# A change to a kernel

A Trainium2 kernel in Tile for eight cores. Each change is traced through the code before it is run; then its result is given, and at the end why.

## The inputs

From the reference program:

~~~python
D_MODEL = 1024
BATCH = 1
SEQ = 2048
DEPTH = 1
CHUNK = 64
WINDOW = 128
WINDOW_CHUNKS = WINDOW // CHUNK
N_Q_HEADS = 8
N_KV_HEADS = 2
Q_PER_KV = N_Q_HEADS // N_KV_HEADS
HEAD_DIM = 64
ATTN_WIDTH = N_Q_HEADS * HEAD_DIM
KV_WIDTH = N_KV_HEADS * HEAD_DIM
SSM_WIDTH = D_MODEL // 2
SSM_GROUP = 16
SSM_GROUPS = SSM_WIDTH // SSM_GROUP
SSM_STATE = 64
DT_MIN = 1e-3
DT_MAX = 1e-1
N_BRANCHES = 2
IN_WIDTH = ATTN_WIDTH + 2 * KV_WIDTH + SSM_WIDTH + N_BRANCHES * D_MODEL
D_FF = 2816
CONV_WIDTH = 3
REL_BUCKETS = 32
REL_MAX_DIST = 128
RMS_EPS = 1e-6
NEG_INF = -1e30
kernel_name = "hybrid_swa_sink_s5_convffn_block"
~~~

The reference program's inputs, by name, type and shape, before any split over the cores:

~~~text
x: bfloat16 [1, 2048, 1024]
w_in: bfloat16 [1, 1024, 3328]
attn_sinks: bfloat16 [1, 8]
w_attn_branch: bfloat16 [1, 512, 1024]
lam_re: bfloat16 [1, 32, 64]
lam_im: bfloat16 [1, 32, 64]
log_dt: bfloat16 [1, 32]
ssm_b_re: bfloat16 [1, 32, 64, 16]
ssm_b_im: bfloat16 [1, 32, 64, 16]
ssm_c_re: bfloat16 [1, 32, 16, 64]
ssm_c_im: bfloat16 [1, 32, 16, 64]
ssm_d: bfloat16 [1, 512]
w_glu: bfloat16 [1, 512, 512]
b_glu: bfloat16 [1, 512]
w_ssm_branch: bfloat16 [1, 512, 1024]
w_out: bfloat16 [1, 1024, 1024]
rel_bias: bfloat16 [32, 8]
norm_mix: bfloat16 [1, 1024]
norm_ffn: bfloat16 [1, 1024]
w_up: bfloat16 [1, 1024, 5632]
conv_w: bfloat16 [1, 3, 5632]
conv_b: bfloat16 [1, 5632]
w_down: bfloat16 [1, 2816, 1024]
norm_final: bfloat16 [1024]
~~~

## The kernel

This version passes the check below. Parts that the changes do not touch are left out, as marked.

~~~python
import math
import ml_dtypes
import numpy as np
import concourse.bass as bass
from concourse import mybir
from concourse import replica_groups as rgp
from concourse.libnrt import CoreAddress
ALL = ("core_a", "core_b", "hbm")
BF = mybir.dt.bfloat16
F32 = mybir.dt.float32
ALU = mybir.AluOpType
ACT = mybir.ActivationFunctionType
AX = mybir.AxisListType
ET = mybir.EngineType
D = 1024
KT = 8
TOK = 256
DFF = 2816
FT = 22
EPS = 1e-6
NEG = -1e30
T = 8
NCH = 256
GROUP = [list(range(8))]
# ... lines 25 to 45 left out
def _bc(ap, axis, n):
    a = ap.unsqueeze(axis)
    shape = list(a.shape)
    shape[axis] = n
    return a.broadcast_to(shape)
def kernel(tc, ins, outs):
    nc = tc.nc
    out = outs[0]
    A = {k: ins[k][tuple(slice(None) for _ in ins[k].shape)] for k in ins}
    dve, act, pool_e, pe = nc.vector, nc.scalar, nc.gpsimd, nc.tensor
# ... lines 56 to 67 left out
    ptab_t = nc.inline_tensor(ptab.astype(bfn), name="c_ptab")
    bias_dram = nc.dram_tensor("bias_scratch", [128, 8, 320], BF)
    from contextlib import ExitStack
    with ExitStack() as es:
        cp = es.enter_context(tc.sbuf_pool(name="cp", bufs=1))
        wp = es.enter_context(tc.sbuf_pool(name="wp", bufs=15))
        mixer = es.enter_context(ExitStack())
        mp = mixer.enter_context(tc.sbuf_pool(name="mp", bufs=1))
        cur = [mixer.enter_context(tc.sbuf_pool(name="mk", bufs=2))]
        ps = es.enter_context(tc.psum_pool(name="ps", bufs=8))
        es.enter_context(nc.allow_non_contiguous_dma("small parameter loads"))
        def sb(name, shape, dt=F32):
            return cp.tile(shape, dt, name=name)
        def mb(name, shape, dt=F32):
            return mp.tile(shape, dt, name=name)
        def pst(shape, dt=F32, name="pt"):
            return ps.tile(shape, dt, name=name, tag="ps")
# ... lines 85 to 91 stand in the diff
        cst_t = sb("cst_t", [128, 128 + NCH + 320], BF)
        ident = cst_t[:, 0:128]
        iota = cst_t[:, 128 : 128 + NCH]
        onehot = cst_t[0:32, 128 + NCH :]
        vec_n = mb("vec_n", [8, 128], BF)
        vec_m = mb("vec_m", [12, 128], BF)
        nc.sync.dma_start(out=x_sb[:, 0, :], in_=xv[:, 0, :])
        nc.scalar.dma_start(out=cst_t[:], in_=ctab_t[:, :])
        nc.sync.dma_start(out=x_sb[:, 1, :], in_=xv[:, 1, :])
# ... lines 101 to 108 stand in the diff
        dve.memset(ca[:], 0.0)
        lall = mb("lall", [128, 8, 64], BF)
# ... lines 111 to 119 stand in the diff
            nc.sync.dma_start(out=w[:].rearrange("p (k n) -> p k n", k=k), in_=view)
            return w[:].rearrange("p (k n) -> p k n", k=k)
        win_v = A["w_in"][0].rearrange("(k p) n -> p k n", p=128)
        def win_chunk(c):
            return wchunk(win_v[:, :, c * 256 : (c + 1) * 256])
# ... lines 125 to 145 stand in the diff
            v = A[nm][0].rearrange("g c p -> (g c) p")
            for dup in range(2):
                nc.sync.dma_start(out=c2[:, j, dup, :], in_=v)
        dsk = mb("dsk", [64, 1], BF)
        nc.sync.dma_start(out=dsk[:], in_=A["ssm_d"].rearrange("o c -> c o"))
        sink_b = mb("sink_b", [128, 8], BF)
        nc.sync.dma_start(out=sink_b[:], in_=A["attn_sinks"][0:1, :].broadcast_to([128, 8]))
        w_g = [win_chunk(5 + i) for i in range(8)]
        nc.sync.dma_start(out=vec_m[0:8, :], in_=A["norm_ffn"].rearrange("o (k p) -> (o k) p", p=128))
        nc.sync.dma_start(out=vec_m[8:12, :], in_=A["b_glu"].rearrange("o (k p) -> (o k) p", p=128))
        def rows_chunks(name, n_rows):
            v = A[name][0].rearrange("(k p) n -> p k n", p=128)
            return [wchunk(v[:, 2 * i : 2 * i + 2, :]) for i in range(n_rows // 256)]
        wab_v = A["w_attn_branch"][0].rearrange("(kv m d) n -> kv d m n", kv=2, d=64)
        w_ab = []
        for i in range(2):
# ... lines 162 to 164 left out
                nc.sync.dma_start(out=wv[64 * kv : 64 * kv + 64], in_=wab_v[kv][:, 2 * i : 2 * i + 2, :])
            w_ab.append(wv)
        w_glu = wchunk(A["w_glu"][0].rearrange("(k p) n -> p k n", p=128))
        w_sb = rows_chunks("w_ssm_branch", 512)
        w_o = rows_chunks("w_out", 1024)
        cv_n = sb("cv_n", [44, 4, 128], BF)
        nc.sync.dma_start(out=cv_n[:, 0:3, :], in_=A["conv_w"][0].rearrange("j (k p) -> k j p", p=128))
        nc.sync.dma_start(out=cv_n[:, 3, :], in_=A["conv_b"].rearrange("o (k p) -> (o k) p", p=128))
        wup_v = A["w_up"][0].rearrange("(k p) n -> p k n", p=128)
        w_up = []
        for c in range(11):
            wv = wchunk(wup_v[:, :, c * 256 : (c + 1) * 256])
            wg = wchunk(wup_v[:, :, DFF + c * 256 : DFF + (c + 1) * 256])
            w_up.append((wv, wg))
        nfin = sb("nfin", [128, D], BF)
        nc.sync.dma_start(out=nfin[:], in_=A["norm_final"].unsqueeze(0).broadcast_to([128, D]))
        w_dn = rows_chunks("w_down", DFF)
        def rstd_of(ss, ss_b, name):
            r = sb(name, [128, 1])
            dve.tensor_scalar(r[:], ss, ss_b, D * EPS, ALU.add, ALU.add)
            pool_e.tensor_tensor(r[:], r[:], mhalf[:], ALU.pow)
            return r
        xps = [pst([128, 4, TOK], BF) for _ in range(2)]
        for t in range(2):
            for k in range(KT):
                pe.transpose(xps[k // 4][:, k % 4, t * 128 : (t + 1) * 128], x_sb[:, t, k * 128 : (k + 1) * 128], ident)
            if t == 0:
                vps = pst([128, 8], BF)
# ... lines 193 to 200 stand in the diff
        act.activation(jn0[:, 0:512], x_sb[:, 1, 0:512], ACT.Square, accum_out=ss[:, 2:3])
        dve.scalar_tensor_tensor(
# ... lines 203 to 233 stand in the diff
        act.activation(dt[:], ldt[:], ACT.Exp)
        xr = mb("xr", [128, 2])
# ... lines 236 to 240 left out
        dve.tensor_tensor(xr[:], lam_re[:], dt[:], ALU.mult)
        dve.scalar_tensor_tensor(phi[:], lam_im[:], 1.0 / (2.0 * math.pi), dt[:], ALU.mult, ALU.mult)
        kx = mb("kx", [128, 2, NP])
        kc = mb("kc", [128, 2, 2, NP])
        for a in range(2):
# ... lines 246 to 271 stand in the diff
        dve.tensor_scalar(rr[:], rot[:, 0], MAGIC, MAGIC, ALU.add, ALU.subtract)
# ... lines 273 to 280 stand in the diff
            ups = [pst([128, TOK]) for _ in range(2)]
            for k in range(KT):
                for j in range(2):
                    pe.matmul(ups[j][:], w_u[i][:, k, j * 128 : j * 128 + 128], hT[:, k, :], start=k == 0, stop=k == KT - 1)
            for j in range(2):
                m = 2 * i + j
                for hf in range(2):
# ... lines 288 to 306 stand in the diff
        shf = mb("shf", [128, 2])
        act.activation(shf[:], phi[:], ACT.Sin, scale=TWO_PI / 2)
        act.activation(ES, ES, ACT.Sin, scale=TWO_PI)
        act.activation(EC, EC, ACT.Sin, scale=-TWO_PI, bias=qpi[:])
        qT = mb("qT", [128, 2, 4, TOK], BF)
        w_qp = wk([128, 4096], BF, "a8", 1)[:].rearrange("p (k m kv d) -> p k m kv d", k=KT, m=4, kv=2)
# ... lines 313 to 318 left out
        def q_mm(m):
            p = pst([128, TOK])
            for j in range(2 * KT):
                k = j % KT
                src = (xh, xl)[j // KT]
                lw = w_qp[:, k, m].rearrange("p kv d -> p (kv d)")
                pe.matmul(p[:], lw, src[:, k, :], start=j == 0, stop=j == 2 * KT - 1)
            qf = wk([128, TOK], F32, "qf", 2)
            dve.scalar_tensor_tensor(qf[:], p[:], 0.125, rrow[:], ALU.mult, ALU.mult)
            act.activation(qT[:, 0, m, :], qf[:], ACT.Copy)
            pool_e.tensor_tensor(qT[:, 1, m, :], qf[:], qT[:, 0, m, :], ALU.subtract)
        kk = mb("kk", [128, 2, 64 + TOK], BF)
        k_mm(1)
        kf = wk([128, TOK], F32, "qf", 2)
# ... lines 333 to 338 stand in the diff
            st = dict(start=k == 0, stop=k == KT - 1)
            pe.matmul(p[0:64, 2, :], hT[:, k, 192:256], w_kv[:, k, 128:256], **st)
        for k in range(KT):
            st = dict(start=k == 0, stop=k == KT - 1)
            pe.matmul(p[:, 1, :], hT[:, k, 64:192], w_kv[:, k, 128:256], **st)
        for k in range(KT):
            st = dict(start=k == 0, stop=k == KT - 1)
            pe.matmul(p[64:128, 0, :], hT[:, k, 0:64], w_kv[:, k, 128:256], **st)
        act.activation(v_sb[0:64, 2, :], p[0:64, 2, :], ACT.Copy)
        act.activation(v_sb[:, 1, :], p[:, 1, :], ACT.Copy)
        act.activation(v_sb[64:128, 0, :], p[64:128, 0, :], ACT.Copy)
        k_send = mb("k_send", [128, 2, 64], BF)
# ... lines 351 to 365 stand in the diff
        dve.reciprocal(e1[:], e1[:])
        dve.scalar_tensor_tensor(em[:], th[:], 2.0, e1[:], ALU.mult, ALU.mult)
        dve.scalar_tensor_tensor(e1[:], mag[:, :, 1], 1.0, em[:], ALU.subtract, ALU.subtract)
        dve.scalar_tensor_tensor(e1[:], xr[:], 1.0, e1[:], ALU.is_gt, ALU.mult)
        dve.tensor_tensor(em[:], em[:], e1[:], ALU.add)
# ... lines 371 to 378 stand in the diff
        dve.tensor_tensor(nr[:], nr[:], t2[:], ALU.add)
        ni = pw[:, 1, :, 1]
        cf = mb("cf", [128, 2, 2])
        dve.tensor_tensor(cf[:, 0], nr[:], lr[:], ALU.mult)
        dve.tensor_tensor(t2[:], ni, li[:], ALU.mult)
        dve.tensor_tensor(cf[:, 1], ni, lr[:], ALU.mult)
        dve.tensor_tensor(t3[:], nr[:], li[:], ALU.mult)
        dve.tensor_tensor(cf[:, 0], cf[:, 0], t2[:], ALU.add)
# ... lines 387 to 403 stand in the diff
                q1 = wk(o, F32, tag + "1", 1)
                for a in range(2):
                    eng.tensor_tensor(q0[:, a], a0[a], b0[a], ALU.mult)
                    eng.tensor_tensor(q1[:, a], a1[a], b1[a], ALU.mult)
                for a in range(2):
                    for b in range(2):
                        P = slice(64 * b, 64 * b + 64)
                        dst = write(ri, a, b)
                        if ri == 0:
# ... lines 413 to 464 stand in the diff
                tp = pst([128, 4, 128], BF)
                for k in range(4):
                    pe.transpose(tp[:, k, :], gx[:, ri, a, 2 * k : 2 * k + 2, :].rearrange("p l c -> p (l c)"), ident)
                if ri == 0:
# ... lines 469 to 493 stand in the diff
        esk = mb("esk", [128, 2, 8])
        pbs = {}
        def att_logits(t):
            ls = wk([128, KT * TOK], F32, "xg", 1)[:, 0:1536].rearrange("p (h k) -> p h k", h=8)
            tq = slice(t * 128, (t + 1) * 128)
            tk = slice(t * 128, t * 128 + 192)
            for mh in range(2):
                lg = [pst([128, 2, 192]) for _ in range(2)]
                for mi in range(2):
                    m = 2 * mh + mi
                    for n, (qi, ki) in enumerate(((0, 0), (1, 0), (0, 1))):
                        for kv in range(2):
                            R = slice(64 * kv, 64 * kv + 64)
# ... lines 507 to 519 left out
            for h_ in range(8):
                act.activation(
                    pb[:, h_, :], ls[:, h_, :], ACT.Exp, bias=mx[:, t, h_ : h_ + 1],
                    accum_out=sm[:, t, h_ : h_ + 1],
# ... lines 524 to 526 left out
        def att_out(t):
# ... lines 528 to 543 left out
            for m in range(4):
                for kv in range(2):
# ... lines 546 to 548 left out
                    pe.matmul(oo, v_sb[:, t, C], pt1[:, h_, :], start=True, stop=False)
                    pe.matmul(oo, v_sb[0:64, t + 1, C], pt2[:, h_, :], start=False, stop=True)
            dve.tensor_copy(attnT[:, :, t * 128 : (t + 1) * 128], o[:])
        gates = wk([128, 4096], BF, "a8", 1)[:].rearrange("p (m t) -> p m t", m=16)
        def gate(m):
            p = pst([128, TOK])
            w = w_g[m // 2]
# ... lines 556 to 561 stand in the diff
        tmp2 = mb("rtmp2", [128, 2, NCH])
        gr = mb("gr", [128, 2, NCH])
        gi = mb("gi", [128, 2, NCH])
        dve.tensor_tensor(wr[:], Sr, EC, ALU.mult)
        dve.tensor_tensor(tmp[:], Si, ES, ALU.mult)
        dve.tensor_tensor(wi[:], Si, EC, ALU.mult)
# ... lines 568 to 575 stand in the diff
            dve.tensor_tensor_scan(gr[:, a, :], r8, wr[:, a, :], 0.0, ALU.mult, ALU.add)
            dve.tensor_tensor_scan(gi[:, a, :], r8, wi[:, a, :], 0.0, ALU.mult, ALU.add)
        pool_e.tensor_tensor(wr[:], gi[:], EC, ALU.mult)
        pool_e.tensor_tensor(wi[:], gr[:], ES, ALU.mult)
# ... lines 580 to 590 stand in the diff
        for a in range(2):
            for ri in range(2):
                pe.matmul(lp[:], gx[:, ri, a, 0, :], ca[:, ri, a, 0:T, :].rearrange("p l c -> p (l c)"), start=n == 0, stop=n == 3)
# ... lines 594 to 596 left out
        dve.scalar_tensor_tensor(lall[0:64, 1, :], ident[0:64, 0:64], dskf[:], lp[:, 0:64], ALU.mult, ALU.add)
        dve.scalar_tensor_tensor(lall[64:128, 0, :], ident[0:64, 0:64], dskf[:], lp[:, 0:64], ALU.mult, ALU.add)
# ... lines 599 to 605 stand in the diff
        y_recv = mb("y_recv", [128, 8, 32, 4], BF)
        ysv = y_send.rearrange("p r c t -> p (r c) t")
        for tau in range(4):
            p = pst([128, NCH])
# ... lines 610 to 624 left out
            act.activation(ysv[:, :, tau], p[:], ACT.Gelu_apprx_tanh)
        with tc.collective(replica_groups=GROUP, shared_outs=[y_recv[:]], sems=1) as cc:
            (s,) = cc.sems
            inc = cc.remote_dma_broadcast_einops(
                y_recv[:].rearrange("p r c t -> p r (c t)"),
                y_send.rearrange("p r c t -> p r (c t)"),
# ... lines 631 to 644 stand in the diff
            for k in range(4):
                pe.matmul(p[:], w_ab[k // 2][:, k % 2, m * 128 : (m + 1) * 128], attnT[:, k, :], start=k == 0, stop=k == 3)
            dve.scalar_tensor_tensor(m1[:, m, :], gates[:, m, :], 1.0, p[:], ALU.add, ALU.mult)
        y2 = mb("y2", [128, 4, TOK], BF)
# ... lines 649 to 665 left out
        mixT = wk([128, KT, TOK], BF, "a4", 1)
        for m in range(8):
            p = pst([128, TOK])
            for k in range(4):
                pe.matmul(p[:], w_sb[k // 2][:, k % 2, m * 128 : (m + 1) * 128], yb[:, k, :], start=k == 0, stop=k == 3)
            m2 = wk([128, TOK], BF, "m2", 2)
            dve.scalar_tensor_tensor(m2[:], gates[:, 8 + m, :], 1.0, p[:], ALU.add, ALU.mult)
            dve.tensor_tensor(mixT[:, m, :], m1[:, m, :], m2[:], ALU.add)
        x2 = sb("x2", [128, 2, D])
# ... lines 675 to 747 stand in the diff
        ov = out[0].rearrange("(r t p) d -> p t r d", t=2, p=128)
        for t in range(2):
            x3 = wk([128, D], F32, "x3", 1)
            for hf in range(2):
                p = pst([128, 512])
                for i in range(FT):
# ... lines 754 to 757 left out
                S = slice(hf * 512, (hf + 1) * 512)
                dve.tensor_tensor(x3[:, S], p[:], x2[:, t, S], ALU.add)
            ss = sb(f"ss3{t}", [128, 1])
            jn = wk([128, D], BF, f"junk{t}", 1)
# ... lines 762 to 767 left out
            with tc.collective(replica_groups=GROUP, shared_outs=[rec], sems=1, alternate_barrier_sems=True) as cc:
                (s,) = cc.sems
                for arm in tc.SwitchCoreId([mybir.EngineType.Pool], n=128):
# ... lines 771 to 773 left out
                    if rank == 0:
                        cc.wait_entry_barrier(synchronizes=[rec])
# ... lines 776 to 779 left out
                        cc.wait_inc(s, tot, acquire=[rec])
                    else:
                        sp = rgp.logical_to_physical_core_id(arm.logical, 0)
                        to = CoreAddress.from_physical(tp_)
                        cc.remote_dma(
                            rec[:, rank, :], o_sb[:], remote_sem=s, pid=to.pnc, routing_id=to.rid,
# ... lines 786 to 789 left out
~~~

## The check

Each version is built for the chip and then run in the instruction-level simulator with its race detector on. The run must end, and the outputs must be finite and agree with the reference within bounds. A version can fail by a data race, a semaphore race, a deadlock, NaN or inf, wrong values, a read of memory that it has not written, or a refusal by the build. The simulator fills memory that was never written with NaN and refuses most reads of bytes that still belong to an earlier tile. Tile gives a tile its slot at its first write; tiles of one tag take their slots in the order in which the code first writes them, while other ready work may be reordered; a deadlock over slots is found when the kernel is built. The race detector takes semaphore waits and drains, with what follows from them, as order. Queue order serves between TensorE's matmuls and transposes, except in the row-tile case below; on another engine it does not order a compute instruction's write after an earlier compute instruction's read, whatever the distance. It also counts as data races, when nothing orders them, two engines on one PSUM bank and 32-partition quadrant, reads included; two matmuls from different row tiles of one tiling mode into one bank and quadrant; and two Pool instructions in which different Q7 cores both read or both write the same 16 partitions, the cores being counted from each operand's start partition. A wait on an engine's compute instruction covers its earlier compute instructions. Most reads of SBUF or PSUM bytes last written under another tensor's name are refused, padding included.

## Change 1, to the kernel above

~~~diff
--- before.py
+++ after.py
@@ -85,7 +85,7 @@
         def wk(shape, dt=F32, tag="wk", bufs=2):
             return cur[0].tile(shape, dt, name=tag, tag=tag, bufs=bufs)
         man = es.enter_context(ExitStack())
-        man.enter_context(tc.manual_schedule(engines={ET.PE, ET.DVE, ET.Activation, ET.SP}))
+        man.enter_context(tc.manual_schedule(engines={ET.PE, ET.DVE, ET.Activation, ET.SP, ET.Pool}))
         NP = 9
         x_sb = sb("x_sb", [128, 2, D], BF)
         xv = A["x"][0].rearrange("(t p) d -> p t d", p=128)
@@ -101,8 +101,6 @@
         nc.scalar.dma_start(out=vec_n[:], in_=A["norm_mix"].rearrange("o (k p) -> (o k) p", p=128))
         ones = sb("ones", [128, 128])
         dve.memset(ones[:], 1.0)
-        warm = sb("warm", [128, 1])
-        act.activation(warm[:], ones[:, 0:1], ACT.Exp)
         gx = mb("gx", [128, 2, 2, T, 64], BF)
         dve.memset(gx[:], 0.0)
         ca = mb("ca", [128, 2, 2, NP, 64], BF)
@@ -111,9 +109,14 @@
         dve.memset(lall[0:64, 0, :], 0.0)
         hst = mb("hst", [128, 2, 2, NCH + 1], BF)
         dve.memset(hst[:, :, :, 0:1], 0.0)
+        bias = mb("bias", [128, 2, 8, 192], BF)
+        dve.memset(bias[:, 1], NEG)
+        ss = mb("ss", [128, 4])
+        dve.memset(ss[:], 0.0)
+        qpi = mb("qpi", [128, 1])
+        dve.memset(qpi[:], math.pi / 2)
         mhalf = sb("mhalf", [128, 1])
         pool_e.memset(mhalf[:], -0.5)
-        bias = mb("bias", [128, 2, 8, 192], BF)
         def wchunk(view):
             w = wp.tile([128, 2048], BF, name="w", tag="w")
             k = view.shape[1]
@@ -125,21 +128,23 @@
         lam_re = mb("lam_re", [128, 2], BF)
         lam_im = mb("lam_im", [128, 2], BF)
         ldt = mb("ldt", [128, 2], BF)
+        nc.scalar.dma_start(out=lam_re[:], in_=A["lam_re"][0].rearrange("(a b) p -> (b p) a", b=2))
+        warm = sb("warm", [128, 1])
+        act.activation(warm[:], ones[:, 0:1], ACT.Exp)
         ldv = A["log_dt"][0:1, :].rearrange("o (a b) -> o b a", b=2)
         for b in range(2):
             nc.gpsimd.dma_start(
                 out=ldt[64 * b : 64 * b + 64, :], in_=ldv[:, b, :].broadcast_to([64, 2])
             )
-        nc.gpsimd.dma_start(out=lam_re[:], in_=A["lam_re"][0].rearrange("(a b) p -> (b p) a", b=2))
         nc.gpsimd.dma_start(out=lam_im[:], in_=A["lam_im"][0].rearrange("(a b) p -> (b p) a", b=2))
+        relb = mb("relb", [32, 8], BF)
+        nc.gpsimd.dma_start(out=relb[:], in_=A["rel_bias"][:, :])
         br = mb("br", [128, 2, 16], BF)
         bi = mb("bi", [128, 2, 16], BF)
         w_kv = win_chunk(2)
         w_u = [win_chunk(3), win_chunk(4)]
         nc.sync.dma_start(out=br[:], in_=A["ssm_b_re"][0].rearrange("(a b) p c -> (b p) a c", b=2))
         nc.sync.dma_start(out=bi[:], in_=A["ssm_b_im"][0].rearrange("(a b) p c -> (b p) a c", b=2))
-        relb = mb("relb", [32, 8], BF)
-        nc.sync.dma_start(out=relb[:], in_=A["rel_bias"][:, :])
         w_q = [wchunk(win_v[:, 4 * i : 4 * i + 4, 0:512]) for i in range(2)]
         c2 = mb("c2", [64, 2, 2, 64], BF)
         for j, nm in enumerate(("ssm_c_re", "ssm_c_im")):
@@ -193,8 +198,6 @@
                 pe.transpose(vps[:], vec_n[0:8, :], ident[0:8, 0:8])
         gmix = sb("gmix", [128, 8])
         dve.tensor_copy(gmix[:], vps[:])
-        ss = mb("ss", [128, 4])
-        dve.memset(ss[:], 0.0)
         jn0 = wk([128, D], BF, "junk0", 1)
         jn1 = wk([128, D], BF, "junk1", 1)
         act.activation(jn0[:], x_sb[:, 0, :], ACT.Square, accum_out=ss[:, 0:1])
@@ -203,31 +206,6 @@
             jn1[:, 512:], x_sb[:, 1, 512:], 1.0, x_sb[:, 1, 512:], ALU.mult, ALU.mult, accum_out=ss[:, 3:4]
         )
         rs = [rstd_of(ss[:, 2 * t : 2 * t + 1], ss[:, 2 * t + 1 : 2 * t + 2], f"rs{t}") for t in range(2)]
-        xh = mb("xh", [128, KT, TOK], BF)
-        xl = wk([128, KT, TOK], BF, "a4", 1)
-        xg = wk([128, KT * TOK], F32, "xg", 1)[:].rearrange("p (k t) -> p k t", k=KT)
-        for k in range(4):
-            act.activation(xh[:, 4 + k, :], xps[1][:, k, :], ACT.Copy, scale=gmix[:, 4 + k : 5 + k])
-        dve.tensor_tensor(xh[:, 0:4, :], xps[0][:], _bc(gmix[:, 0:4], 2, TOK), ALU.mult)
-        for k in range(KT):
-            act.activation(xg[:, k, :], xps[k // 4][:, k % 4, :], ACT.Copy, scale=gmix[:, k : k + 1])
-            pool_e.tensor_tensor(xl[:, k, :], xg[:, k, :], xh[:, k, :], ALU.subtract)
-        rrow_p = pst([128, TOK])
-        dg = wk([128, TOK], F32, "qf", 2)[:].rearrange("p (t n) -> p t n", t=2)
-        for t in range(2):
-            dve.tensor_scalar(dg[:, t, :], ident, rs[t][:], 32.0, ALU.mult, ALU.mult)
-        rrow = mb("rrow", [128, TOK])
-        hT = mb("hT", [128, KT, TOK], BF)
-        k_ps = pst([128, TOK])
-        def k_mm(lo):
-            for k in range(KT):
-                pe.matmul(k_ps[:], w_kv[:, k, 0:128], (xh, xl)[lo][:, k, :], start=lo == 0 and k == 0, stop=lo == 1 and k == KT - 1)
-        k_mm(0)
-        for t in range(2):
-            pe.matmul(rrow_p[:, t * 128 : (t + 1) * 128], ones[:], dg[:, t, :], start=True, stop=True)
-        dve.tensor_copy(rrow[:], rrow_p[:])
-        for k in range(KT):
-            dve.scalar_tensor_tensor(hT[:, k, :], xps[k // 4][:, k % 4, :], gmix[:, k : k + 1], rrow[:], ALU.mult, ALU.mult)
         TWO_PI = 6.283185
         MAGIC = 12582912.0
         dt = mb("dt", [128, 2])
@@ -246,26 +224,55 @@
             dve.tensor_scalar(kx[:, a, :], iota[:, 0:NP], xr[:, a : a + 1], None, ALU.mult)
         dve.tensor_scalar(t2[:], phi[:], MAGIC, MAGIC, ALU.add, ALU.subtract)
         mag = mb("mag", [128, 2, NP])
-        act.activation(mag[:], kx[:], ACT.Exp)
         xm = mb("xm", [128, 2])
         dve.tensor_scalar(xm[:], xr[:], 1.0, None, ALU.min)
         dve.tensor_tensor(phi[:], phi[:], t2[:], ALU.subtract)
         th = mb("th", [128, 2])
-        act.activation(th[:], xm[:], ACT.Tanh, scale=0.5)
         dve.tensor_copy(lr[:], lam_re[:])
         dve.tensor_copy(li[:], lam_im[:])
         for a in range(2):
             dve.tensor_scalar(kc[:, 0, a, :], iota[:, 0:NP], phi[:, a : a + 1], None, ALU.mult)
         rk = mb("rk", [128, 2, NP])
         rot = mb("rot", [128, 2, 2, NCH])
-        rr = wk([128, 2, NCH], F32, "rw", 1)
         den = mb("den", [128, 2])
         dve.tensor_tensor(den[:], lr[:], lr[:], ALU.mult)
         dve.tensor_scalar(rk[:], kc[:, 0], MAGIC, MAGIC, ALU.add, ALU.subtract)
         dve.tensor_tensor(t2[:], li[:], li[:], ALU.mult)
         dve.tensor_tensor(kc[:, 0], kc[:, 0], rk[:], ALU.subtract)
-        act.activation(kc[:, 1], kc[:, 0], ACT.Abs)
         dve.tensor_tensor(den[:], den[:], t2[:], ALU.add)
+        xh = mb("xh", [128, KT, TOK], BF)
+        xl = wk([128, KT, TOK], BF, "a4", 1)
+        xg = wk([128, KT * TOK], F32, "xg", 1)[:].rearrange("p (k t) -> p k t", k=KT)
+        for k in range(KT):
+            act.activation(xg[:, k, :], xps[k // 4][:, k % 4, :], ACT.Copy, scale=gmix[:, k : k + 1])
+            if k == 3:
+                act.activation(mag[:], kx[:], ACT.Exp)
+                act.activation(th[:], xm[:], ACT.Tanh, scale=0.5)
+                act.activation(kc[:, 1], kc[:, 0], ACT.Abs)
+            dve.tensor_copy(xh[:, k, :], xg[:, k, :])
+            pool_e.tensor_tensor(xl[:, k, :], xg[:, k, :], xh[:, k, :], ALU.subtract)
+        bp = pst([8, 320])
+        pe.matmul(bp[:], relb[:], onehot, start=True, stop=True)
+        bv = mb("bv", [8, 320], BF)
+        act.activation(bv[:], bp[:], ACT.Copy)
+        nc.gpsimd.dma_start(out=bias_dram[:, :, :].rearrange("q h k -> h q k"), in_=_bc(bv[:], 1, 128))
+        rrow_p = pst([128, TOK])
+        dg = wk([128, TOK], F32, "qf", 2)[:].rearrange("p (t n) -> p t n", t=2)
+        for t in range(2):
+            dve.tensor_scalar(dg[:, t, :], ident, rs[t][:], 32.0, ALU.mult, ALU.mult)
+        rrow = mb("rrow", [128, TOK])
+        hT = mb("hT", [128, KT, TOK], BF)
+        k_ps = pst([128, TOK])
+        def k_mm(lo):
+            for k in range(KT):
+                pe.matmul(k_ps[:], w_kv[:, k, 0:128], (xh, xl)[lo][:, k, :], start=lo == 0 and k == 0, stop=lo == 1 and k == KT - 1)
+        k_mm(0)
+        for t in range(2):
+            pe.matmul(rrow_p[:, t * 128 : (t + 1) * 128], ones[:], dg[:, t, :], start=True, stop=True)
+        dve.tensor_copy(rrow[:], rrow_p[:])
+        for k in range(KT):
+            dve.tensor_tensor(hT[:, k, :], xg[:, k, :], rrow[:], ALU.mult)
+        rr = wk([128, 2, NCH], F32, "rw", 1)
         for a in range(2):
             dve.tensor_scalar(rot[:, 0, a, :], iota, kc[:, 0, a, 8:9], None, ALU.mult)
         dve.reciprocal(den[:], den[:])
@@ -273,8 +280,6 @@
         dve.tensor_tensor(rot[:, 0], rot[:, 0], rr[:], ALU.subtract)
         act.activation(rot[:, 1], rot[:, 0], ACT.Abs)
         ES, EC = rot[:, 0], rot[:, 1]
-        qpi = mb("qpi", [128, 1])
-        dve.memset(qpi[:], TWO_PI / 4)
         u_send = wk([128, 1024], BF, "xsend", 1)[:].rearrange("p (r s c) -> p r s c", r=8, s=4)
         u_recv = mb("u_recv", [128, 8, 4, 32], BF)
         for i in range(2):
@@ -288,19 +293,10 @@
                     src = ups[j][64 * hf : 64 * hf + 64, :].rearrange("p (c j s) -> p s j c", j=4, s=2)
                     for s_ in range(2):
                         dst = u_send[64 * (1 - s_) : 64 * (1 - s_) + 64, 2 * m + hf]
-                        if s_ == 0:
+                        if j == 1:
                             dve.tensor_copy(dst, src[:, s_])
                         else:
                             act.activation(dst, src[:, s_], ACT.Copy)
-        with tc.collective(replica_groups=GROUP, shared_outs=[u_recv[:]], sems=1) as cc:
-            (s,) = cc.sems
-            inc = cc.remote_dma_broadcast_einops(
-                u_recv[:].rearrange("p r s c -> p r (s c)"),
-                u_send.rearrange("p r s c -> p r (s c)"),
-                remote_sem=s,
-                rearrange="R p S f -> S p R f",
-            )
-            cc.wait_inc(s, inc, acquire=[u_recv[:]])
         sc_k = mb("sc_k", [128, 2, 2, NP])
         act.activation(sc_k[:, 0], kc[:, 0], ACT.Sin, scale=TWO_PI)
         act.activation(sc_k[:, 1], kc[:, 1], ACT.Sin, scale=-TWO_PI, bias=qpi[:])
@@ -333,6 +329,16 @@
         dve.tensor_tensor(kf[:], k_ps[:], rrow[:], ALU.mult)
         act.activation(kk[:, 0, 64:], kf[:], ACT.Copy)
         dve.tensor_tensor(kk[:, 1, 64:], kf[:], kk[:, 0, 64:], ALU.subtract)
+        cst = mb("cst", [128, 2, 2, 16])
+        for ri in range(2):
+            ctp = pst([128, 64], BF)
+            pe.transpose(ctp[:], c2[:, ri].rearrange("p a b -> p (a b)"), ident[0:64, 0:64])
+            for b in range(2):
+                P = slice(64 * b, 64 * b + 64)
+                act.activation(
+                    cst[P, ri], ctp[P, :].rearrange("p (a b c) -> p b a c", a=2, b=2)[:, b], ACT.Copy,
+                    scale=(1.0, -1.0)[ri],
+                )
         v_sb = mb("v_sb", [128, 3, 128], BF)
         p = pst([128, 3, 128])
         for k in range(KT):
@@ -351,15 +357,6 @@
         dve.tensor_copy(k_send[:], kk[:, :, TOK:])
         k_recv = mb("k_recv", [128, 8, 128], BF)
         v_recv = mb("v_recv", [64, 8, 128], BF)
-        with tc.collective(replica_groups=GROUP, shared_outs=[k_recv[:], v_recv[:]], sems=1) as cc:
-            (s,) = cc.sems
-            inc = cc.remote_dma_broadcast_einops(
-                k_recv[:], k_send[:].rearrange("p a b -> p (a b)"), remote_sem=s, repeat="R p f -> S p R f"
-            )
-            inc += cc.remote_dma_broadcast_einops(
-                v_recv[:], v_sb[0:64, 2, :], remote_sem=s, repeat="R p f -> S p R f"
-            )
-            cc.wait_inc(s, inc, acquire=[k_recv[:], v_recv[:]])
         em = mb("em", [128, 2])
         e1 = mb("e1", [128, 2])
         dve.tensor_scalar(e1[:], th[:], -1.0, 1.0, ALU.mult, ALU.add)
@@ -371,8 +368,6 @@
         pw = mb("pw", [128, 2, 2, NP])
         dve.tensor_tensor(pw[:, 0], mag[:], sc_k[:, 1], ALU.mult)
         dve.tensor_tensor(pw[:, 1], mag[:], sc_k[:, 0], ALU.mult)
-        npi = mb("npi", [128, 2, NP])
-        pool_e.tensor_scalar(npi[:], pw[:, 1], -1.0, None, ALU.mult)
         nr = mb("nr", [128, 2])
         dve.tensor_tensor(nr[:], em[:], sc_k[:, 1, :, 1], ALU.mult)
         dve.scalar_tensor_tensor(t2[:], shf[:], -2.0, shf[:], ALU.mult, ALU.mult)
@@ -387,17 +382,6 @@
         dve.tensor_tensor(cf[:, 1], cf[:, 1], t3[:], ALU.subtract)
         dve.tensor_tensor(cf[:, 0], cf[:, 0], den[:], ALU.mult)
         dve.tensor_tensor(cf[:, 1], cf[:, 1], den[:], ALU.mult)
-        q_mm(0)
-        bb = mb("bb", [128, 2, 2, 16])
-        tb = mb("tb", [128, 2, 2, 16])
-        cre, cim = _bc(cf[:, 0], 2, 16), _bc(cf[:, 1], 2, 16)
-        dve.tensor_tensor(bb[:, 0], br[:], cre, ALU.mult)
-        dve.tensor_tensor(tb[:, 0], bi[:], cim, ALU.mult)
-        dve.tensor_tensor(bb[:, 1], bi[:], cre, ALU.mult)
-        dve.tensor_tensor(tb[:, 1], br[:], cim, ALU.mult)
-        dve.tensor_tensor(bb[:, 0], bb[:, 0], tb[:, 0], ALU.subtract)
-        dve.tensor_tensor(bb[:, 1], bb[:, 1], tb[:, 1], ALU.add)
-        q_mm(1)
         def cprod(eng, o, pre, pim, vre, vim, write, tag):
             for ri, (a0, b0, a1, b1) in enumerate(((pre, vre, pim, vim), (pre, vim, pim, vre))):
                 q0 = wk(o, F32, tag + "0", 1)
@@ -413,52 +397,77 @@
                             eng.tensor_tensor(dst, q0[P, a], q1[P, a], ALU.subtract)
                         else:
                             eng.tensor_tensor(dst, q0[P, a], q1[P, a], ALU.add)
-        cprod(
-            dve,
-            [128, 2, T, 16],
-            [_bc(pw[:, 0, a, 0:T], 2, 16) for a in range(2)],
-            [_bc(pw[:, 1, a, 0:T], 2, 16) for a in range(2)],
-            [_bc(bb[:, 0, a], 1, T) for a in range(2)],
-            [_bc(bb[:, 1, a], 1, T) for a in range(2)],
-            lambda ri, a, b: gx[64 * b : 64 * b + 64, ri, a, :, 16 * (2 * a + b) : 16 * (2 * a + b) + 16],
-            "cp",
-        )
-        bp = pst([8, 320])
-        pe.matmul(bp[:], relb[:], onehot, start=True, stop=True)
-        bv = mb("bv", [8, 320], BF)
-        act.activation(bv[:], bp[:], ACT.Copy)
-        nc.gpsimd.dma_start(out=bias_dram[:, :, :].rearrange("q h k -> h q k"), in_=_bc(bv[:], 1, 128))
-        base = bias_dram[:, :, :]
-        toep = bass.AP(base.tensor, 127, [[8 * 320 - 1, 128], [320, 8], [1, 192]])
-        pid = nc.gpsimd.partition_id()
-        ptab_s = sb("ptab_s", [64, 3], BF)
-        nc.gpsimd.dma_start(out=ptab_s[:], in_=ptab_t[bass.ds(pid, 1), :, :].rearrange("o k n -> (o k) n"))
-        for t in range(2):
-            nc.gpsimd.dma_start(out=bias[:, t], in_=toep)
-            pool_e.memset(bias[0:64, t, :, 128:192], NEG)
-            pool_e.memset(bias[64:128, t, :, 0:64], NEG)
-        q_mm(2)
-        q_mm(3)
-        cst = mb("cst", [128, 2, 2, 16])
-        for ri in range(2):
-            ctp = pst([128, 64], BF)
-            pe.transpose(ctp[:], c2[:, ri].rearrange("p a b -> p (a b)"), ident[0:64, 0:64])
-            for b in range(2):
-                P = slice(64 * b, 64 * b + 64)
-                act.activation(
-                    cst[P, ri], ctp[P, :].rearrange("p (a b c) -> p b a c", a=2, b=2)[:, b], ACT.Copy,
-                    scale=(1.0, -1.0)[ri],
-                )
-        cprod(
-            pool_e,
-            [128, 2, NP, 16],
-            [_bc(pw[:, 0, a], 2, 16) for a in range(2)],
-            [_bc(npi[:, a], 2, 16) for a in range(2)],
-            [_bc(cst[:, 0, a], 1, NP) for a in range(2)],
-            [_bc(cst[:, 1, a], 1, NP) for a in range(2)],
-            lambda ri, a, b: ca[64 * b : 64 * b + 64, ri, a, :, 16 * (2 * a + b) : 16 * (2 * a + b) + 16],
-            "cq",
-        )
+        with tc.collective(replica_groups=GROUP, shared_outs=[u_recv[:]], sems=1) as cc:
+            (s,) = cc.sems
+            inc = cc.remote_dma_broadcast_einops(
+                u_recv[:].rearrange("p r s c -> p r (s c)"),
+                u_send.rearrange("p r s c -> p r (s c)"),
+                remote_sem=s,
+                rearrange="R p S f -> S p R f",
+            )
+            base = bias_dram[:, :, :]
+            for h0, k0 in ((0, 0), (64, 64)):
+                toep = bass.AP(base.tensor, h0 * (8 * 320 - 1) + 127 + k0, [[8 * 320 - 1, 64], [320, 8], [1, 128]])
+                nc.gpsimd.dma_start(out=bias[h0 : h0 + 64, 1, :, k0 : k0 + 128], in_=toep)
+            npi = mb("npi", [128, 2, NP])
+            pool_e.tensor_scalar(npi[:], pw[:, 1], -1.0, None, ALU.mult)
+            cprod(
+                pool_e,
+                [128, 2, NP, 16],
+                [_bc(pw[:, 0, a], 2, 16) for a in range(2)],
+                [_bc(npi[:, a], 2, 16) for a in range(2)],
+                [_bc(cst[:, 0, a], 1, NP) for a in range(2)],
+                [_bc(cst[:, 1, a], 1, NP) for a in range(2)],
+                lambda ri, a, b: ca[64 * b : 64 * b + 64, ri, a, :, 16 * (2 * a + b) : 16 * (2 * a + b) + 16],
+                "cq",
+            )
+            pid = nc.gpsimd.partition_id()
+            ptab_s = sb("ptab_s", [64, 3], BF)
+            nc.gpsimd.dma_start(out=ptab_s[:], in_=ptab_t[bass.ds(pid, 1), :, :].rearrange("o k n -> (o k) n"))
+            cc.wait_inc(s, inc, acquire=[u_recv[:]])
+        with tc.collective(replica_groups=GROUP, shared_outs=[k_recv[:], v_recv[:]], sems=1) as cc:
+            (s,) = cc.sems
+            inc = cc.remote_dma_broadcast_einops(
+                k_recv[:], k_send[:].rearrange("p a b -> p (a b)"), remote_sem=s, repeat="R p f -> S p R f"
+            )
+            inc += cc.remote_dma_broadcast_einops(
+                v_recv[:], v_sb[0:64, 2, :], remote_sem=s, repeat="R p f -> S p R f"
+            )
+            q_mm(0)
+            bb = mb("bb", [128, 2, 2, 16])
+            tb = mb("tb", [128, 2, 2, 16])
+            cre, cim = _bc(cf[:, 0], 2, 16), _bc(cf[:, 1], 2, 16)
+            dve.tensor_tensor(bb[:, 0], br[:], cre, ALU.mult)
+            dve.tensor_tensor(tb[:, 0], bi[:], cim, ALU.mult)
+            dve.tensor_tensor(bb[:, 1], bi[:], cre, ALU.mult)
+            dve.tensor_tensor(tb[:, 1], br[:], cim, ALU.mult)
+            dve.tensor_tensor(bb[:, 0], bb[:, 0], tb[:, 0], ALU.subtract)
+            dve.tensor_tensor(bb[:, 1], bb[:, 1], tb[:, 1], ALU.add)
+            q_mm(1)
+            cprod(
+                dve,
+                [128, 2, T, 16],
+                [_bc(pw[:, 0, a, 0:T], 2, 16) for a in range(2)],
+                [_bc(pw[:, 1, a, 0:T], 2, 16) for a in range(2)],
+                [_bc(bb[:, 0, a], 1, T) for a in range(2)],
+                [_bc(bb[:, 1, a], 1, T) for a in range(2)],
+                lambda ri, a, b: gx[64 * b : 64 * b + 64, ri, a, :, 16 * (2 * a + b) : 16 * (2 * a + b) + 16],
+                "cp",
+            )
+            q_mm(2)
+            q_mm(3)
+            vps = pst([128, 12], BF)
+            pe.transpose(vps[:], vec_m[:], ident[0:12, 0:12])
+            vecs = sb("vecs", [128, 12])
+            dve.tensor_copy(vecs[:], vps[:])
+            bgh = sb("bgh", [128, 4])
+            dve.tensor_scalar(bgh[:], vecs[:, 8:12], 0.5, None, ALU.mult)
+            cvp = pst([128, 4, 44], BF)
+            for j in range(4):
+                pe.transpose(cvp[:, j, :], cv_n[:, j, :], ident[0:44, 0:44])
+            cv = sb("cv", [128, 4, 44])
+            dve.tensor_copy(cv[:], cvp[:])
+            cc.wait_inc(s, inc, acquire=[k_recv[:], v_recv[:]])
         wst = mb("wst", [128, 2, 2, 4, 128], BF)
         for ri in range(2):
             for a in range(2):
@@ -469,25 +478,6 @@
                     dve.tensor_copy(wst[:, ri, a], tp[:])
                 else:
                     act.activation(wst[:, ri, a], tp[:], ACT.Copy)
-        sps = []
-        for ri in range(2):
-            p = pst([128, 2, NCH])
-            for a in range(2):
-                for j in range(4):
-                    pe.matmul(p[:, a, :], wst[:, ri, a, 3 - j, :], u_recv[:, :, j, :], start=j == 0, stop=j == 3)
-            sps.append(p)
-        Sr, Si = sps[0][:], sps[1][:]
-        hmask = mb("hmask", [64, 1])
-        dve.tensor_copy(hmask[:], ptab_s[:, 2:3])
-        dve.tensor_scalar(bias[0:64, 0, :, 0:64], bias[0:64, 0, :, 0:64], hmask[:], None, ALU.add)
-        sink = mb("sink", [128, 8])
-        dve.tensor_copy(sink[:], sink_b[:])
-        pidv = dve.partition_id()
-        prev = dve.snap((pidv + 7) % 8)
-        dve.tensor_copy(
-            kk[:, :, 0:64], k_recv[:, bass.ds(prev, 1), :].rearrange("p o (a b) -> p (o a) b", a=2)
-        )
-        dve.tensor_copy(v_sb[0:64, 0, :], v_recv[:, bass.ds(prev, 1), :].rearrange("p o f -> p (o f)"))
         attnT = mb("attnT", [128, 4, TOK], BF)
         mx = mb("mx", [128, 2, 8])
         sm = mb("sm", [128, 2, 8])
@@ -556,6 +546,28 @@
             for k in range(KT):
                 pe.matmul(p[:], w[:, k, (m % 2) * 128 : (m % 2) * 128 + 128], hT[:, k, :], start=k == 0, stop=k == KT - 1)
             act.activation(gates[:, m, :], p[:], ACT.Tanh, scale=0.5)
+        for m in range(4):
+            gate(m)
+        sps = []
+        for ri in range(2):
+            p = pst([128, 2, NCH])
+            for a in range(2):
+                for j in range(4):
+                    pe.matmul(p[:, a, :], wst[:, ri, a, 3 - j, :], u_recv[:, :, j, :], start=j == 0, stop=j == 3)
+            sps.append(p)
+        Sr, Si = sps[0][:], sps[1][:]
+        hmask = mb("hmask", [64, 1])
+        dve.tensor_copy(hmask[:], ptab_s[:, 2:3])
+        dve.tensor_copy(bias[:, 0], bias[:, 1])
+        dve.tensor_scalar(bias[0:64, 0, :, 0:64], bias[0:64, 0, :, 0:64], hmask[:], None, ALU.add)
+        sink = mb("sink", [128, 8])
+        dve.tensor_copy(sink[:], sink_b[:])
+        pidv = dve.partition_id()
+        prev = dve.snap((pidv + 7) % 8)
+        dve.tensor_copy(
+            kk[:, :, 0:64], k_recv[:, bass.ds(prev, 1), :].rearrange("p o (a b) -> p (o a) b", a=2)
+        )
+        dve.tensor_copy(v_sb[0:64, 0, :], v_recv[:, bass.ds(prev, 1), :].rearrange("p o f -> p (o f)"))
         wr = wk([128, 2, NCH], F32, "rw", 1)
         wi = mb("wi", [128, 2, NCH])
         tmp = mb("rtmp", [128, 2, NCH])
@@ -568,8 +580,6 @@
         dve.tensor_tensor(tmp2[:], Sr, ES, ALU.mult)
         dve.tensor_tensor(wr[:], wr[:], tmp[:], ALU.add)
         pool_e.tensor_tensor(wi[:], wi[:], tmp2[:], ALU.subtract)
-        gate(0)
-        gate(1)
         att_logits(0)
         for a in range(2):
             r8 = mag[:, a, 8:9].broadcast_to([128, NCH])
@@ -580,11 +590,11 @@
         dve.tensor_tensor(tmp[:], gr[:], EC, ALU.mult)
         dve.tensor_tensor(tmp2[:], gi[:], ES, ALU.mult)
         dve.tensor_tensor(hst[:, 0, :, 1:], tmp[:], tmp2[:], ALU.subtract)
-        for m in range(2, 5):
+        for m in range(4, 7):
             gate(m)
         att_logits(1)
         dve.tensor_tensor(hst[:, 1, :, 1:], wr[:], wi[:], ALU.add)
-        for m in range(5, 9):
+        for m in range(7, 10):
             gate(m)
         lp = pst([64, T * 64])
         n = 0
@@ -599,7 +609,7 @@
         act.activation(lall[0:64, 2:8, :], lp[:, 64 : 7 * 64].rearrange("p (l c) -> p l c", c=64), ACT.Copy)
         act.activation(lall[64:128, 1:8, :], lp[:, 64:].rearrange("p (l c) -> p l c", c=64), ACT.Copy)
         att_out(0)
-        for m in range(9, 11):
+        for m in range(10, 12):
             gate(m)
         att_out(1)
         y_send = wk([128, 1024], BF, "xsend", 1)[:].rearrange("p (r c t) -> p r c t", r=8, c=32)
@@ -631,14 +641,8 @@
                 remote_sem=s, rearrange="R p S f -> S p R f",
             )
             cc.wait_inc(s, inc, acquire=[y_recv[:]])
-        for m in range(11, 16):
+        for m in range(12, 16):
             gate(m)
-        vps = pst([128, 12], BF)
-        pe.transpose(vps[:], vec_m[:], ident[0:12, 0:12])
-        vecs = sb("vecs", [128, 12])
-        dve.tensor_copy(vecs[:], vps[:])
-        bgh = sb("bgh", [128, 4])
-        dve.tensor_scalar(bgh[:], vecs[:, 8:12], 0.5, None, ALU.mult)
         m1 = mb("m1", [128, 8, TOK], BF)
         for m in range(8):
             p = pst([128, TOK])
@@ -675,73 +679,101 @@
         h2T = sb("h2T", [128, KT, TOK + 2], BF)
         hal_s = sb("hal_s", [16, D], BF)
         h2s = {}
-        for t in (1, 0):
+        ss2 = mb("ss2", [128, 4])
+        dve.memset(ss2[:], 0.0)
+        def out_mm(t):
             for hf in range(2):
+                S = slice(hf * 512, (hf + 1) * 512)
                 p = pst([128, 512])
                 for k in range(KT):
                     pe.matmul(
-                        p[:], mixT[:, k, t * 128 : (t + 1) * 128],
-                        w_o[k // 2][:, k % 2, hf * 512 : (hf + 1) * 512], start=k == 0, stop=k == KT - 1,
+                        p[:], mixT[:, k, t * 128 : (t + 1) * 128], w_o[k // 2][:, k % 2, S],
+                        start=k == 0, stop=k == KT - 1,
                     )
-                dve.scalar_tensor_tensor(
-                    x2[:, t, hf * 512 : (hf + 1) * 512], p[:], 0.25, x_sb[:, t, hf * 512 : (hf + 1) * 512],
-                    ALU.mult, ALU.add,
+                dve.scalar_tensor_tensor(x2[:, t, S], p[:], 0.25, x_sb[:, t, S], ALU.mult, ALU.add)
+                jn = wk([128, D], BF, f"junk{t}", 1)
+                act.activation(jn[:, 0:512], x2[:, t, S], ACT.Square, accum_out=ss2[:, 2 * t + hf : 2 * t + hf + 1])
+            r = rstd_of(ss2[:, 2 * t : 2 * t + 1], ss2[:, 2 * t + 1 : 2 * t + 2], f"rs2{t}")
+            dve.tensor_scalar(r[:], r[:], 32.0, None, ALU.mult)
+            h2 = wk([128, D], BF, "h", 2)
+            h2s[t] = h2
+            act.activation(h2[:, 512:], x2[:, t, 512:], ACT.Copy, scale=r[:])
+            dve.tensor_scalar(h2[:, 0:512], x2[:, t, 0:512], r[:], None, ALU.mult)
+        def h2_tr(t):
+            for hf in range(2):
+                tp = pst([128, 4, 128], BF)
+                for k in range(4):
+                    kk_ = 4 * hf + k
+                    pe.transpose(tp[:, k, :], h2s[t][:, kk_ * 128 : (kk_ + 1) * 128], ident)
+                c = slice(2 + t * 128, 2 + (t + 1) * 128)
+                if hf == 0:
+                    dve.tensor_tensor(h2T[:, 0:4, c], tp[:], _bc(vecs[:, 0:4], 2, 128), ALU.mult)
+                else:
+                    for k in range(4):
+                        act.activation(h2T[:, 4 + k, c], tp[:, k, :], ACT.Copy, scale=vecs[:, 4 + k : 5 + k])
+        out_mm(1)
+        with tc.collective(replica_groups=GROUP, shared_outs=[hal_s[:]], sems=1) as cc:
+            (s,) = cc.sems
+            inc = cc.remote_dma_broadcast_einops(
+                hal_s[:], h2s[1][126:128, :], remote_sem=s, repeat="R p f -> S (R p) f"
+            )
+            cc.wait_inc(s, inc, acquire=[hal_s[:]])
+        out_mm(0)
+        h2_tr(1)
+        mixer.close()
+        fp = es.enter_context(tc.sbuf_pool(name="fp", bufs=1, reuse_waits="tile"))
+        cur[0] = es.enter_context(tc.sbuf_pool(name="fk", bufs=2, reuse_waits="tile"))
+        gT = fp.tile([128, FT, TOK], BF, name="gT")
+        def up_mm(p, i, side, c0, c1):
+            w = w_up[i // 2][side]
+            for k in range(KT):
+                pe.matmul(
+                    p[:, c0:c1], w[:, k, (i % 2) * 128 : (i % 2) * 128 + 128], h2T[:, k, c0:c1],
+                    start=k == 0, stop=k == KT - 1,
                 )
-            ss = mb(f"ss2{t}", [128, 1])
-            jn = wk([128, D], BF, f"junk{t}", 1)
-            act.activation(jn[:], x2[:, t, :], ACT.Square, accum_out=ss[:])
-            r = rstd_of(ss[:], 0.0, f"rs2{t}")
-            h2 = wk([128, D], BF, "h", 2)
-            dve.tensor_scalar(h2[:], x2[:, t, :], r[:], 32.0, ALU.mult, ALU.mult)
-            h2s[t] = h2
-            if t == 1:
-                with tc.collective(replica_groups=GROUP, shared_outs=[hal_s[:]], sems=1) as cc:
-                    (s,) = cc.sems
-                    inc = cc.remote_dma_broadcast_einops(
-                        hal_s[:], h2[126:128, :], remote_sem=s, repeat="R p f -> S (R p) f"
-                    )
-                    cc.wait_inc(s, inc, acquire=[hal_s[:]])
-            tp = pst([128, KT, 128], BF)
-            for k in range(KT):
-                pe.transpose(tp[:, k, :], h2[:, k * 128 : (k + 1) * 128], ident[:])
-            for hf in range(2):
-                dve.tensor_tensor(
-                    h2T[:, 4 * hf : 4 * hf + 4, 2 + t * 128 : 2 + (t + 1) * 128],
-                    tp[:, 4 * hf : 4 * hf + 4, :],
-                    _bc(vecs[:, 4 * hf : 4 + 4 * hf], 2, 128),
-                    ALU.mult,
-                )
+        ups = {}
+        early = [(i // 2, i % 2) for i in range(5)]
+        for e in early:
+            ups[e] = pst([128, TOK + 2])
+            up_mm(ups[e], *e, 130, TOK + 2)
+        h2_tr(0)
         hp_ = pst([128, KT, 2])
         for k in range(KT):
             pe.matmul(hp_[:, k, :], hal_s[:, k * 128 : (k + 1) * 128], ptab_s[0:16, 0:2], start=True, stop=True)
         dve.tensor_tensor(h2T[:, :, 0:2], hp_[:], _bc(vecs[:, 0:8], 2, 2), ALU.mult)
-        cvp = pst([128, 4, 44], BF)
-        for j in range(4):
-            pe.transpose(cvp[:, j, :], cv_n[:, j, :], ident[0:44, 0:44])
-        cv = sb("cv", [128, 4, 44])
-        dve.tensor_copy(cv[:], cvp[:])
-        mixer.close()
-        fp = es.enter_context(tc.sbuf_pool(name="fp", bufs=1, reuse_waits="tile"))
-        cur[0] = es.enter_context(tc.sbuf_pool(name="fk", bufs=2, reuse_waits="tile"))
-        gT = fp.tile([128, FT, TOK], BF, name="gT")
+        pend = []
+        def flush():
+            if pend:
+                i, val, gt = pend.pop()
+                gg = wk([128, TOK], BF, "gg", 3)
+                act.activation(gg[:], gt[:], ACT.Gelu_apprx_tanh)
+                pool_e.tensor_tensor(gT[:, i, :], gg[:], val[:], ALU.mult)
         for i in range(FT):
-            res = []
+            pp = []
+            for side in range(2):
+                if (i, side) in ups:
+                    p = ups[(i, side)]
+                    up_mm(p, i, side, 0, 130)
+                else:
+                    p = pst([128, TOK + 2])
+                    up_mm(p, i, side, 0, TOK + 2)
+                pp.append(p)
+            a1, a2, a3 = [], [], []
             for side in range(2):
                 f = i + side * FT
-                w = w_up[i // 2][side]
-                p = pst([128, TOK + 2])
-                for k in range(KT):
-                    pe.matmul(p[:], w[:, k, (i % 2) * 128 : (i % 2) * 128 + 128], h2T[:, k, :], start=k == 0, stop=k == KT - 1)
-                a1 = wk([128, TOK], F32, f"a1{side}", 3)
-                act.activation(a1[:], p[:, 2:], ACT.Identity, scale=cv[:, 2, f : f + 1], bias=cv[:, 3, f : f + 1])
-                a2 = wk([128, TOK], F32, f"a2{side}", 3)
-                dve.scalar_tensor_tensor(a2[:], p[:, 1 : TOK + 1], cv[:, 1, f : f + 1], a1[:], ALU.mult, ALU.add)
-                a3 = wk([128, TOK], BF if side == 0 else F32, f"a3{side}", 3)
-                dve.scalar_tensor_tensor(a3[:], p[:, 0:TOK], cv[:, 0, f : f + 1], a2[:], ALU.mult, ALU.add)
-                res.append(a3)
-            gg = wk([128, TOK], BF, "gg", 3)
-            act.activation(gg[:], res[1][:], ACT.Gelu_apprx_tanh)
-            pool_e.tensor_tensor(gT[:, i, :], gg[:], res[0][:], ALU.mult)
+                a1.append(wk([128, TOK], F32, f"a1{side}", 3))
+                act.activation(a1[side][:], pp[side][:, 2:], ACT.Identity, scale=cv[:, 2, f : f + 1], bias=cv[:, 3, f : f + 1])
+            flush()
+            for side in range(2):
+                f = i + side * FT
+                a2.append(wk([128, TOK], F32, f"a2{side}", 2))
+                dve.scalar_tensor_tensor(a2[side][:], pp[side][:, 1 : TOK + 1], cv[:, 1, f : f + 1], a1[side][:], ALU.mult, ALU.add)
+            for side in range(2):
+                f = i + side * FT
+                a3.append(wk([128, TOK], BF if side == 0 else F32, f"a3{side}", 3))
+                dve.scalar_tensor_tensor(a3[side][:], pp[side][:, 0:TOK], cv[:, 0, f : f + 1], a2[side][:], ALU.mult, ALU.add)
+            pend.append((i, a3[0], a3[1]))
+        flush()
         man.close()
         o_recv = fp.tile([128, 2, 8, D], BF, name="o_recv")
         pool_e.memset(o_recv[:], 0.0)
~~~

### Trace

1. The diff, in order.
- Pool joins `manual_schedule`, beside PE, DVE, Activation and SP.
- `warm` moves behind a scalar-queue load of `lam_re`. `bias[:, 1]`, `ss` and `qpi` get early DVE memsets. `relb` goes to the gpsimd queue.
- `xh/xl/xg` are built later; `xh` comes from a DVE copy of `xg`, and `hT` from `xg * rrow`.
- `bp`, `bv` and the `bias_dram` write move up. `rr` (tag "rw") moves.
- The `u_send` copies are split by `j`. `cst` moves before `v_sb`.
- The u collective now encloses the Toeplitz loads, `npi`, Pool `cprod` and `ptab_s`.
- The k/v collective now encloses `q_mm(0..3)`, `bb`, DVE `cprod`, the `vec_m` transpose and the `cv_n` transposes.
- Gates 0..3 stand after `wst`. `sps`, `hmask` and the halo copies follow them, and the other gates are regrouped.
- `out_mm`, `h2_tr`, five early up-projection tiles, `mixer.close()` before `h2_tr(0)`, a delayed `flush`, and `a2` with 2 buffers.

2. Bias. Before, element (q, h, k) came from offset `127 + 2559 q + 320 h + k`. The new loads use `h0 * 2559 + 127 + k0`. For h0 = k0 = 64 the first element is q = 64, k = 64, at 64*2559 + 191, the same as the old formula. The last is q = 127, k = 191, also unchanged. The rectangles are rows 0..63 with columns 0..127, and rows 64..127 with columns 64..191. The remainder keeps the `NEG` of `dve.memset(bias[:, 1], NEG)`, which was the old masked area. `dve.tensor_copy(bias[:, 0], bias[:, 1])` fills half 0 before `hmask` is added. Values and coverage agree.

3. Pool order at the front. Pool runs the `mhalf` memset, the DMAs, the `pow` calls, eight `xl` subtractions, and then the `bias_dram` DMA that needs `bv`. `bv` needs `bp`, which needs `relb` (already issued by Pool) and `onehot` (scalar queue). PE issues `bp` before `k_mm(0)`, so nothing there waits on a later Pool instruction. In the u collective, `npi` reads `pw` and `cprod` reads `cst`. Both are written by DVE and ACT from lines above, `cst` from PE transposes of `c2`. `c2` is loaded after `w_q`, with five weight slots taken out of 15, so this closes.

4. `xh` and `hT`. `xg[:, k, :]` is the fp32 scaled transpose, and `xh` is its bf16 rounding. `xl` is the difference as before. `hT` is `xg * rrow`, the old product with `gmix` already applied. GpSimd reads only SBUF here. The later "xg" tile in `att_logits` is first written after these reads. No fault.

5. The moved transposes need a look at the loads behind them. `vec_m` is loaded on SP directly after `w_g`. The line for `cv_n` is `nc.sync.dma_start(out=cv_n[:, 0:3, :], ...)`, and it stands after `w_glu`, `w_sb` and `w_o`. Does SP reach it before PE needs it? The weight tiles share tag "w" in `wp`, with `bufs=15`. In first-write order:
- #1 `w_kv`; #2, #3 `w_u`; #4, #5 `w_q`
- #6..#13 `w_g[0..7]`
- #14, #15 `w_ab`
- #16 `w_glu`
- #17, #18 `w_sb` (512/256 = 2)
- #19..#22 `w_o` (1024/256 = 4)

The allocation lines of `w_ab` are left out. The use `w_ab[k // 2][:, k % 2, m * 128 : ...]` with m up to 7 shows two views of 2 x 1024 = 2048 elements, exactly the shape of the "w" tile. The count takes them as such.

6. Releases. Twenty-two tiles in 15 slots need seven released before #22 is written. #16 to #20 take the slots of `w_kv`, `w_u` and `w_q`: `w_kv` is free after the k and v matmuls. `w_u` is free after `ups`. `w_q` is free once `w_qp` is made. All five are used above the `cv_n` transposes. #21 needs a sixth release. `w_ab`, `w_glu` and `w_sb` are all read later, so the earliest candidate is `w_g[0]`, read by `gate(0)` and `gate(1)` through `w = w_g[m // 2]`. #22 needs `w_g[1]`, read by gates 2 and 3.

7. Where do those gates stand on PE? The new order is `q_mm(0)` .. `q_mm(3)`, the transpose of `vec_m`, `pe.transpose(cvp[:, j, :], cv_n[:, j, :], ident[0:44, 0:44])` for j = 0..3, the end of the collective block, the `wst` transposes, and then `for m in range(4): gate(m)`. No gate call precedes the `cvp` loop. PE and SP are both in `manual_schedule`, so each keeps the written order.

8. The chain is therefore:
- PE's `cvp` transpose waits for the `cv_n` DMA.
- The `cv_n` DMA is on SP behind the DMAs of #21 and #22.
- #21 waits for a slot freed by `gate(0)` and `gate(1)`.
- Those matmuls are on PE behind the `cvp` transpose.

Can anything free a slot otherwise? `w_ab` is read in the `m1` loop and `w_glu` and `w_sb` later still, all on PE behind the same transpose. The cycle is closed. Before the change, `cvp` stood after the whole out projection, with all 16 gates above it, so `cv_n` could arrive. A slot cycle of this kind is found when the kernel is built.

9. Collectives. Each `wait_inc` follows its own sends, and the enclosed Pool work depends on DVE and ACT lines written above. Apart from step 8, the enclosed PE and DVE work reads neither `u_recv` nor `k_recv`.

10. PSUM at the tail. Five early tiles, two from `h2_tr(0)` and `hp_` make 8, the bufs of `ps`. The early matmuls write columns 130..257, from `h2T` columns written by `h2_tr(1)`. The later start covers 0..129 of the same bank. By the Trainium skill's PSUM page, the first matmul of a group clears the written bits of the bank, not its data. The first group is finished by then, so its sums survive.

11. `h2_tr(0)` reads `h2s[0]`, a tile of the `mk` pool, after `mixer.close()`. The `fp` and `fk` tiles are first written after those reads, and their pools have `reuse_waits="tile"`. Whether the builder accepts a read after the close is not shown, so this is a minor doubt. The early up tiles write PSUM only.

12. `ss2` is cleared before its four accumulations, and `r` is scaled by 32 before both halves of `h2`. In the FFN loop `a2` keeps 2 buffers, each consumed by its `a3` in the same trip, and `flush` handles one pending entry per trip with three `a3` buffers. These close.

13. Weighing. The certain fault is the circular wait between the `cv_n` transposes on PE and the weight loads ahead of `cv_n` on SP. It holds on every schedule, given that `w_ab` takes two "w" slots. The read after `mixer.close()` is only possible. The forecast is a deadlock over slots, reported at build.

Verdict before the run: it deadlocks (chance of passing: 7 in 100).

### Result

The version deadlocked.

~~~text
concourse.bass_interp.DeadlockException: Deadlock detected!
Tile w_205 (needed by I-206, InstDMACopy from kernel.py::123) is waiting for a slot of tag 'w' (without tag= or offset=, a tile's tag is its name) of pool 'wp' (bufs=15); all of that tag's slots are held by w_171, w_173, w_175, w_177, w_179, w_181, w_183, w_185, w_189, w_192, w_195, w_197, w_199, w_201, w_203.
If the tiles on a line above must be live at the same time, raise bufs= for their tag or give some of them another tag.
Core 0, ins I-208, InstDMACopy from kernel.py::123 deadlocked waiting for instruction I-206, InstDMACopy from kernel.py::123 to start in instruction I-208
Core 0, ins I-210, InstDMACopy from kernel.py::176 deadlocked waiting for instruction I-208, InstDMACopy from kernel.py::123 to start in instruction I-210
Core 0, ins I-211, InstDMACopy from kernel.py::177 deadlocked waiting for instruction I-210, InstDMACopy from kernel.py::176 to start in instruction I-211
Core 0, ins I-213, InstDMACopy from kernel.py::123 deadlocked waiting for instruction I-208, InstDMACopy from kernel.py::123 to start in instruction I-213
Core 0, ins I-213, InstDMACopy from kernel.py::123 deadlocked waiting for instruction I-211, InstDMACopy from kernel.py::177 to start in instruction I-213
Core 0, ins I-223, InstDMACopy from kernel.py::123 deadlocked waiting for instruction I-221, InstDMACopy from kernels/tile_own_7
~~~

## Trying a fix

Step 8 found this cycle. Tile `w_205`, loaded by I-206, is #21, `w_o[2]`; I-208 loads #22; I-210 and I-211, from lines 176 and 177, load `cv_n`. The message is cut after I-223. Loading `cv_n` before `w_ab`, ahead of every slot wait, keeps the moved transposes.

~~~diff
--- before.py
+++ after.py
@@ -159,4 +159,7 @@
         nc.sync.dma_start(out=vec_m[0:8, :], in_=A["norm_ffn"].rearrange("o (k p) -> (o k) p", p=128))
         nc.sync.dma_start(out=vec_m[8:12, :], in_=A["b_glu"].rearrange("o (k p) -> (o k) p", p=128))
+        cv_n = sb("cv_n", [44, 4, 128], BF)
+        nc.sync.dma_start(out=cv_n[:, 0:3, :], in_=A["conv_w"][0].rearrange("j (k p) -> k j p", p=128))
+        nc.sync.dma_start(out=cv_n[:, 3, :], in_=A["conv_b"].rearrange("o (k p) -> (o k) p", p=128))
         def rows_chunks(name, n_rows):
             v = A[name][0].rearrange("(k p) n -> p k n", p=128)
@@ -173,7 +176,4 @@
         w_sb = rows_chunks("w_ssm_branch", 512)
         w_o = rows_chunks("w_out", 1024)
-        cv_n = sb("cv_n", [44, 4, 128], BF)
-        nc.sync.dma_start(out=cv_n[:, 0:3, :], in_=A["conv_w"][0].rearrange("j (k p) -> k j p", p=128))
-        nc.sync.dma_start(out=cv_n[:, 3, :], in_=A["conv_b"].rearrange("o (k p) -> (o k) p", p=128))
         wup_v = A["w_up"][0].rearrange("(k p) n -> p k n", p=128)
         w_up = []
~~~

Only 13 weight tiles precede `cv_n` now, so SP reaches it without a slot wait and PE passes `cvp` to gates 0 to 3, which free slots for #21 and #22. The tile count and its space stay the same. The deadlock may have hidden a second fault: Pool's fixed order around the collectives, or the read of `h2s[0]` after `mixer.close()`. Neither shows a cycle, so passing is likelier than not. Chance of passing: 70 in 100.

The patched version passed the check.

The run confirms that the deadlock is gone and that the later `mixer.close()` and collective lines pass with it; the patched version was not run on a chip. The patch cures the fault: `cv_n` no longer stands behind a slot wait, and the transposes stay where the change put them. It gives up only that the loads of `w_ab`, `w_glu`, `w_sb` and `w_o` now queue behind the two loads of `cv_n`. The number #21 counts `w_ab` through left-out lines.

## Why change 1 failed

The rule, from the code and the message: a load that a fixed queue order keeps behind a slot wait arrives only once a tile holding one of that tag's slots has had its last use, so a use of that load must not hold back the last use of every one of those tiles. The printed lines of the message show only loads; that the readers of the holders stand behind `cvp` on PE is read from the code, and the pass of the patched version bears it out. Before the change all 16 gates stood ahead of `cvp` on PE, which protected it. The build stops while the instructions are being ordered, so no program exists and nothing reaches a chip.

The trace in hindsight. Steps 5 to 8 decided it. Steps 5 and 6 rested on left-out lines for `w_ab` having two tiles of tag `w`; the 15 holders listed bear that out. Step 11 left open whether `h2_tr(0)` after `mixer.close()` is accepted; the patched version keeps those lines, so the check accepts them.

To carry over. When a read is moved earlier on a manually scheduled engine, find its load on the issuing queue and count the rotating tiles loaded before it. Every slot those loads need beyond `bufs` must be released by work that does not wait for the moved read.
